# A change to a kernel

A Trainium2 kernel in raw Bass. Each change is traced through the code before it is run; then its result is given, and at the end why.

## The inputs

From the reference program:

~~~python
D_MODEL = 1024
BATCH = 1
SEQ = 512
DEPTH = 1
CHUNK = 64
GMLP_BLOCK = 128
GMLP_WIDTH = D_MODEL
GMLP_GROUPS = 8
GMLP_GROUP_DIM = GMLP_WIDTH // GMLP_GROUPS
MLSTM_HEADS = 4
MLSTM_HEAD_DIM = 256
MLSTM_WIDTH = MLSTM_HEADS * MLSTM_HEAD_DIM
CONV_K = 4
FFN_DIM = 4 * D_MODEL
EPS = 1e-6
OFF_U = 0
OFF_V = OFF_U + GMLP_WIDTH
OFF_Q = OFF_V + GMLP_WIDTH
OFF_K = OFF_Q + MLSTM_WIDTH
OFF_MV = OFF_K + MLSTM_WIDTH
OFF_O = OFF_MV + MLSTM_WIDTH
OFF_I = OFF_O + MLSTM_WIDTH
OFF_F = OFF_I + MLSTM_HEADS
OFF_GA = OFF_F + MLSTM_HEADS
OFF_GB = OFF_GA + D_MODEL
IN_COLS = OFF_GB + D_MODEL
_first_inputs = first_inputs
_narrow_inputs = first_inputs
DEPTH_2 = 2
HEAD_DIM = 64
A_HEADS = 4
DILATED_PATTERNS = ((128, 1), (512, 4), (2048, 16))
WIN_BLOCK = 64
B_HEADS = 8
MLA_Q_LORA = 384
MLA_KV_LORA = 256
MLA_NOPE = 64
MLA_ROPE = 32
MLA_V = 64
ROPE_THETA = 10000.0
C_HEADS = 4
DIFF_QK = 32
DIFF_V = 64
D_FF = 2816
QUERY_BLOCK = 128
NEG_INF = -1e30
def setup_inputs(seed=0):
    out = dict(first_inputs(seed))
    for name, value in second_inputs(seed + 1).items():
        if name != "x":
            out[name + "_2"] = value
    return out
def setup_inputs(seed=0):
    import zlib
    import numpy as np
    out = dict(_drawn_inputs(seed))
    spreads = {}
    factors = {'conv_b': 6.487,
     'ffn1_norm_2': 8.0,
     'mix_norm_2': 8.0,
     'mla_q_norm_2': 8.0,
     'mla_w_uq_2': 5.788,
     'mla_kv_norm_2': 8.0,
     'diff_lambda_q1_2': 8.0,
     'diff_lambda_k1_2': 8.0,
     'diff_lambda_q2_2': 8.0,
     'diff_lambda_k2_2': 8.0,
     'diff_head_norm_2': 41.789,
     'ffn2_norm_2': 8.0,
     'final_norm_2': 8.061}
    for name, (base, spread) in spreads.items():
        noise = np.random.default_rng([zlib.crc32(name.encode()), seed]).standard_normal(out[name].shape)
        drawn = base * np.exp(spread * noise) if base else spread * noise
        out[name] = __import__('jax').numpy.asarray(drawn.astype(out[name].dtype))
    for name, factor in factors.items():
        out[name] = (out[name] * factor).astype(out[name].dtype)
    return out
~~~

## The kernel

This version passes the check below. Parts that the changes do not touch are left out, as marked.

~~~python
import math
from contextlib import ExitStack
import numpy as np
import concourse.bass as bass
from concourse import mybir
F32 = mybir.dt.float32
I32 = mybir.dt.int32
ACT = mybir.ActivationFunctionType
ALU = mybir.AluOpType
AX_X = mybir.AxisListType.X
P = 128
S = 512
ST = S // P
D = 1024
# ... lines 15 to 76 left out
    for layer in range(LAYERS):
# ... lines 78 to 80 left out
    for name, layer, n, groups in phases:
# ... lines 82 to 156 left out
def turn_uses():
# ... lines 158 to 161 left out
    for layer in range(LAYERS):
        for n in range(ATT_STEPS + 7):
# ... lines 164 to 167 left out
            if pair_ending(n - 4) is not None:
                use((layer, "norm", pair_ending(n - 4)), "act")
# ... lines 170 to 179 left out
def build(nc: bass.Bass, A: dict, out: bass.AP):
    with ExitStack() as ctx:
# ... lines 182 to 184 left out
        def sem(name):
            if name not in names:
                names[name] = ctx.enter_context(nc.semaphore(name))
            return names[name]
        h = sb("h", [P, DT, S])
        xn = sb("xn", [P, DT, S])
        ring = sb("ring", [P, RING, SLOT_UNITS * UNIT])
        cols = sb("cols", [P, N_COLS])
        rs = sb("rs", [P, S])
        consts = sb("consts_sb", [P, N_CONSTS, P])
        stat = sb("stat", [P, 64])
        mod = sb("mod", [P, 48])
        arena = sb("arena", [P, 33792])
        ps = ctx.enter_context(nc.psum_tensor("ps", [P, 8, S], F32))
        ident, swap, ones = consts[:, IDENT, :], consts[:, SWAP, :], consts[:, ONES, :]
        def part(at, tiles, width=S):
            return arena[:, at:at + tiles * width].rearrange("p (t s) -> p t s", t=tiles)
        merged = part(0, 8)
        qf = part(4096, 8)
        kf = part(8192, 8)
        mv = part(12288, 4, D)
        so = part(16384, 8)
        tmp = part(20480, 4)
        first_sq = part(4096, 8)
        neg_m = part(22528, 4)
        e_mt = part(24576, 4)
        def cell_w(hd, j):
            at = (30720, 32000, 26624, 28672)[hd] + (0, 512, 896, 1152)[j]
            return arena[:, at:at + S - j * P]
        v_tok = part(4096, 4, D)
        first_v = part(8192, 2, 4 * S)
        gu = kf
        ws_t = part(12288, GROUPS, P)
        bs_row = part(13312, GROUPS, P)
        mix_base = part(14336, GROUPS, P)
        hid1 = part(0, FF_TILES)
        rows = arena[0:4, 26624:26624 + 8 * S].rearrange("p (t s) -> p t s", t=8)
        wif = arena[:, 0:DT * 36].rearrange("p (k m) -> p k m", k=DT)
        gate_b = sb("gate_b", [4, 2])
        gain_a = stat[:, 48:56]
        r_col = stat[:, 56:60]
        eps_col = stat[:, 0:1]
        c_row = arena[:, 15360:16384]
        gain1 = stat[:, 8:16]
        gain2 = stat[:, 16:24]
        x1_t = arena[:, 22528:26624].rearrange("p (j q s) -> p j q s", j=4, q=4)
        gate1 = arena[:, 32768:33536].rearrange("p (b s) -> p b s", b=3)
        a_col = stat[:, 24:40].rearrange("p (t h) -> p t h", t=ST)
        mv_mean = stat[:, 40:56].rearrange("p (t h) -> p t h", t=ST)
        ssq = sb("ssq", [P, S])
        nrm = sb("nrm", [P, 3, ST])
        bn = sb("bn", [P, ST, 2, 6])
        bn_mv = sb("bn_mv", [P, ST, 2])
        cell_rows = nc.dram_tensor("cell_rows", (HEADS, 2, S), F32, kind="Internal").ap()
        hid2 = part(0, F_TILES)
        hid_t = arena[:, 11264:19712].rearrange("p (j q s) -> p j q s", j=3, q=F_HALF)
        xn_t = arena[:, 19712:23808].rearrange("p (j q s) -> p j q s", j=4, q=4)
        rq = arena[:, 23808:24320]
        square_of = part(27392, 2)
        gate_w = arena[:, 26624:27392].rearrange("p (b s) -> p b s", b=3)
        gate_out = arena[:, 14336:15104].rearrange("p (b s) -> p b s", b=3)
        up_w = sb("up_w", [P, 1, S])
        hid1_t = arena[:, 16384:25600].rearrange("p (j q s) -> p j q s", j=3, q=12)
        xn1_t = [arena[:, at:at + 4 * HALF].rearrange("p (q s) -> p q s", q=4) for at in (25600, 27392, 28416)]
        sums = arena[:, 29696:33792].rearrange("p (c w) -> p c w", c=2)
        proj = part(0, 14)
        v_ac = part(7168, ST)
        v_b = part(9216, ST)
        q_b = part(11264, B_HEADS)
        k_b = part(15360, B_HEADS)
        probs = part(19456, 6)
        mixed = [proj[:, 10, :], proj[:, 11, :], proj[:, 12, :], arena[:, 26624:27136], proj[:, 7, :], proj[:, 8, :],
                 proj[:, 13, :], proj[:, 6, :]]
        qr = xn[:, 2:4, :]
        def prob(unit):
            return probs[:, unit % 8, :] if unit % 8 < 6 else qr[:, unit % 2, :]
        def bias_a(n):
            if n == 3:
                return proj[:, Q_IN:Q_IN + 2, :]
            at = (4, 6, 0)[WINDOW_AT[n]]
            return xn[:, at:at + 2, :]
        head_tmp = xn[:, 4:6, :]
        spread_inv = proj[:, 4:6, :]
        dist = part(24576, ST)
        cos_t = arena[:, 28672:29184]
        sin_t = arena[:, 29184:29696]
        lam_in = sb("lam_in", [P, LAYERS, 4, 32])
        lam_w = sb("lam_w", [P, 32])
        lam_s = sb("lam_s", [P, 4])
        pos_i = arena[:, 28416:28416 + S + ST].bitcast(I32)
        probs_t = [arena[:, at:at + ST * S].rearrange("p (t s) -> p t s", t=ST) for at in (29696, 31744, 0, 22528)]
        minima = sb("minima", [P, 8])
        sums_p = sb("sums_p", [P, 2, 2, ST])
        inv_p = sb("inv_p", [P, 2, 2, ST])
        other = sb("other", [P, 2, 3, ST])
        def sums_of(chunk_number):
            if chunk_number >= FIRST_PAIRS:
                return sums[:, chunk_number % 2, :]
            at = ((16384, 18432) if chunk_number < 8 else (12288, 30720))[chunk_number % 2]
            return arena[:, at:at + 4 * S]
        def summed(chunk_number, product):
            if chunk_number < FIRST_PAIRS:
                return sem("pool_summed"), 4 * chunk_number + "dcbf".index(product) + 1
            return sem("summed"), chunk_number - FIRST_PAIRS + 1
        def gate_of(number):
            if SEVENS[number][0] == "out2":
                return gate_out
            return gate1 if number < FIRST_PAIRS else gate_w
        def out_t(j, q):
            at = 7168 + HALF * (3 * q + j) if 3 * q + j < 8 else 4608 if q == 2 else 11264 + HALF * j
            return arena[:, at:at + HALF]
        def chunk(name, c, it, per_it, layer):
            at = CHUNK_AT[name, it * per_it + c]
            return at % RING, at // RING + layer * (LAYER_CHUNKS // RING)
        def bank(name, t, it, per_it, layer):
            at = TILE_AT[name, it * per_it + t]
            return at % BANKS, at // BANKS + layer * (LAYER_TILES // BANKS)
        def wait(eng, name, value):
            if not (isinstance(value, int) and value <= 0):
                eng.wait_ge(sem(name), value)
        def wait_chunk(pe, name, c, it=0, per_it=0, layer=0):
            slot, before = chunk(name, c, it, per_it, layer)
            pe.wait_ge(sem(f"landed{slot}"), 16 * before + 16)
        def wait_bank(pe, name, t, it=0, per_it=0, layer=0):
            b, before = bank(name, t, it, per_it, layer)
            wait(pe, f"evacuated{b}", before)
        def wait_evacuated(eng, name, t, it=0, per_it=0, layer=0):
            b, before = bank(name, t, it, per_it, layer)
            eng.wait_ge(sem(f"evacuated{b}"), before + 1)
        def evacuated_count(name, t, layer=0):
            b, before = bank(name, t, 0, 0, layer)
            return sem(f"evacuated{b}"), before + 1
        def evacuated(name, t):
            return sem(f"evacuated{TILE_AT[name, t] % BANKS}")
        def bank_ap(name, t, layer=0):
            return ps[:, TILE_AT[name, t] % BANKS + (BANKS if name in ("mix", "uq", "turn", "uk", "uv") else 0), :]
        def joins(n):
            return sum(1 for m in range(n) if step(m)[0] == "C")
        def turn_bank(key):
            return ps[:, TURN_BANKS[TURN[key][0] % 3], :]
        def wait_turn_bank(pe, key):
            at = TURN[key][0]
            if at > 2:
                engine, n = TURN_READS[at - 3]
                pe.wait_ge(sem(f"turns_{engine}"), n + 1)
        def wait_turned(eng, key):
            eng.wait_ge(sem("turned"), TURN[key][0] + 1)
        def wait_turn_read(eng, key):
            _, engine, n = TURN[key]
            eng.wait_ge(sem(f"turns_{engine}"), n + 1)
        def last_turn(layer, j, u):
            return max((k for k in TURN if k[:2] == (layer, "turn") and k[3] == u and pair_of(k[2]) == j),
                       key=lambda k: TURN[k][0])
        def steps(eng, total, per_body, body, peel=0):
            full = total // per_body
            for it in range(full):
                body(it, range(per_body))
            if total % per_body:
                body(full, range(total % per_body))
        def wait_tile(eng, name, u, it=0, layer=0):
            K, upc, total, per = SHAPES[name]
            it, u = it + u // per, u % per
            unit = u * K + K - 1
            if (unit + 1) % upc == 0:
                slot, before = chunk(name, unit // upc, it, per * K // upc, layer)
                eng.wait_ge(sem(f"used{slot}"), before + 1)
# ... lines 351 to 354 left out
        def pe_product(pe, name, moving, layer=0, between=None):
# ... lines 356 to 375 left out
        def pe_token_product(pe, name, half, tile_base, layer=0, between=None):
# ... lines 377 to 391 left out
        def wait_token_tile(eng, name, half, st, layer=0, halves=2):
# ... lines 393 to 479 left out
        def _(pool):
# ... lines 481 to 513 left out
            for hd in range(HEADS):
                for which, places in enumerate((neg_m, e_mt)):
                    row = cell_rows[hd:hd + 1, which, :].to_broadcast([P, S])
# ... lines 517 to 532 left out
            def bias(layer, n):
# ... lines 534 to 536 left out
                every = dist[:, n % ST:n % ST + 1, :].to_broadcast([P, 2, S])
                nc.gpsimd.tensor_tensor(bias_a(n), bias_a(n), every, ALU.add).then_inc(sem("biases"), 1)
# ... lines 539 to 569 left out
        def _(pe):
# ... lines 571 to 680 left out
            def spread_rows(st):
                if st == 1:
                    pe.wait_ge(sem("rows_ready"), 1)
                    pe.wait_ge(sem("pair_taken"), FIRST_PAIRS)
                    for i in range(ST):
                        mm = nc.tensor.matmul(ps[:, 7, i * HEADS:(i + 1) * HEADS], rows[:, 2, i * P:(i + 1) * P],
                                              ident[0:HEADS, 0:HEADS], start=True, stop=True)
# ... lines 688 to 812 left out
            def end_turn(place, blocks, done=True):
                half, st = place
                at = end_bank(half, st)
                for block in blocks:
                    u = END_TILES[half][block]
                    mm = nc.tensor.transpose(ps[:, at, block * P:(block + 1) * P], xn[:, u, st * P:(st + 1) * P], ident)
# ... lines 819 to 832 left out
            def end_last():
# ... lines 834 to 838 left out
                end_sums(square_of[:, 0, :])
                pe.wait_ge(sem("sq_made"), end_squares + 8)
                end_sums(square_of[:, 1, :], last=True).then_inc(sem("nrm_sum"), 1)
# ... lines 842 to 871 left out
            for layer in range(LAYERS):
# ... lines 873 to 928 left out
                            elif final:
                                mm.then_inc(sem("first_tokens"), 1)
                token_pair(0)
                token_pair(1)
                pe.wait_ge(sem("pair_taken"), SEVEN_AT["in_v", layer, 0] + 1)
                pe.wait_ge(sem("q_normed"), Q_TILES * layer + Q_TILES)
                pe_product(pe, "uq", lambda k: proj[:, Q_IN + k, :], layer, turn_queries)
                pe.wait_ge(sem("kv_normed"), KV_TILES * layer + KV_TILES)
                wait_chunk(pe, "ukv", 0, layer=layer)
                slot = chunk("ukv", 0, 0, 0, layer)[0]
                for t in range(4):
                    wait_bank(pe, "uk", t, layer=layer)
                    for k in range(KV_TILES):
                        w = ring[:, slot, (t * KV_TILES + k) * UNIT:(t * KV_TILES + k + 1) * UNIT]
                        mm = nc.tensor.matmul(bank_ap("uk", t), w, proj[:, KV_IN + k, :], start=(k == 0),
                                              stop=(k == KV_TILES - 1))
                    mm.then_inc(sem("uk_tile"), 1)
                for t in range(ST):
                    wait_bank(pe, "uv", t, layer=layer)
                    for k in range(KV_TILES):
                        w = ring[:, slot, (8 + 4 * k) * UNIT:(12 + 4 * k) * UNIT]
                        mm = nc.tensor.matmul(bank_ap("uv", t), proj[:, KV_IN + k, t * P:(t + 1) * P], w,
                                              start=(k == 0), stop=(k == KV_TILES - 1))
                    mm.then_inc(sem("uv_tile" if t < ST - 1 else f"used{slot}"), 1)
                def scores(n):
                    kind, g, i = step(n)
                    if n == 0:
                        pe.wait_ge(sem("projected"), 14 * layer + 14)
                        wait_evacuated(pe, "turn", 1, layer=layer)
                        for t in range(ST):
                            wait_evacuated(pe, "uv", t, layer=layer)
                        pe.wait_ge(sem("v_scaled"), layer + 1)
                    if n > 1:
                        name = "exps" if step(n - 2)[0] == "B" else "minima"
                        pe.wait_ge(sem(name), UNITS_2 * layer + 2 * (n - 2) + 2)
                    if kind == "B" and i == 0 and g == 0:
                        pe.wait_ge(sem("zeros"), 4 * layer + 4)
                        pe.wait_ge(sem("k_placed"), 16 * B_HEADS * (layer + 1))
                        pe.wait_ge(sem("q_placed"), 16 * B_HEADS * (layer + 1))
                    qs = slice(i * P, (i + 1) * P)
                    for u in range(2):
                        if kind == "A":
                            r = slice(64 * u, 64 * u + 64)
                            q, k = proj[r, QA_IN + g, qs], proj[r, KA_IN + g, :]
                        elif kind == "C":
                            r = slice(64 * (g % 2) + 32 * u, 64 * (g % 2) + 32 * u + 32)
                            q, k = proj[r, QC_IN + g // 2, qs], proj[r, KC_IN + g // 2, :]
                        else:
                            q, k = q_b[:, 2 * g + u, qs], k_b[:, 2 * g + u, :]
                        mm = nc.tensor.matmul(ps[:, 2 * (n % 2) + u, :], q, k, start=True, stop=True)
                    mm.then_inc(sem("scores"), 1)
                def turn(n):
                    kind, _, i = step(n)
                    for u in ((i % 2,) if kind == "C" else (0, 1)):
                        unit = 2 * n if kind == "C" else 2 * n + u
                        if kind == "C":
                            pe.wait_ge(sem("joined"), 16 * layer + joins(n) + 1)
                        else:
                            pe.wait_ge(sem("exps"), UNITS_2 * layer + unit + 1)
                        wait_turn_bank(pe, (layer, "turn", n, u))
                        for kt in range(ST):
                            mm = nc.tensor.transpose(turn_bank((layer, "turn", n, u))[:, kt * P:(kt + 1) * P],
                                                     prob(unit)[:, kt * P:(kt + 1) * P], ident)
                        mm.then_inc(sem("turned"), 1)
                def weigh(j):
                    kind, g = PAIRS[j]
                    wait(pe, "mixed", 8 * layer + j)
                    for u in range(2):
                        wait_turn_read(pe, last_turn(layer, j, u))
                    for kt in range(ST):
                        for u in range(2):
                            if kind == "A":
                                v = v_ac[:, kt, 64 * (2 * g + u):64 * (2 * g + u) + 64]
                            elif kind == "C":
                                v = v_ac[:, kt, 256 + 64 * (g - 1 + u):256 + 64 * (g - 1 + u) + 64]
                            else:
                                v = v_b[:, kt, 64 * (2 * g + u):64 * (2 * g + u) + 64]
                            mm = nc.tensor.matmul(ps[64 * u:64 * u + 64, 6, :], v, probs_t[2 * (j % 2) + u][:, kt, :],
                                                  start=(kt == 0), stop=(kt == ST - 1))
                    mm.then_inc(sem("weighed"), 1)
# ... lines 1009 to 1018 stand in the diff
                    wait_turn_bank(pe, (layer, "head", c))
                    nc.tensor.matmul(turn_bank((layer, "head", c)), consts[:, HEAD_ONES, :], head_tmp[:, 0, :],
                                     start=True, stop=True).then_inc(sem("turned"), 1)
                for n in range(ATT_STEPS + 7):
                    if n < ATT_STEPS:
                        scores(n)
                    if 0 <= n - 3 < ATT_STEPS:
                        turn(n - 3)
                    if pair_ending(n - 4) is not None:
                        weigh(pair_ending(n - 4))
                    if head_pair(n - 7) is not None:
                        head_sums(head_pair(n - 7))
                for p in range(DOWN_PAIRS):
                    seven("out2", layer, p, UP_QUADS, out2_operand,
                          (lambda product, quad: (sem("out_sums"), 4 * layer + quad + 1)) if p == 0 else None,
                          "aefdcbg" if p == 0 else "aebdgcf", by_quads=p == 0)
                ffn("b", 3 * layer + 2, layer)
            end_last()
        @block.scalar
        def _(act):
            def take_first(number):
                act.wait_ge(sem("pair_a"), number + 1)
                wait(act, "pair_taken", number)
                nc.scalar.activation(gate_of(number)[:, 2, :], ps[:, 4 * half_of(number) + 3, 0:HALF], ACT.Copy)\
                    .then_inc(sem("first_taken"), 1)
            def first_pairs(name, places, function, used=None):
                n = dict(FIRST_PRODUCTS)[name]
                for p in range(n):
                    number = SEVEN_AT[name, 0, p]
                    take_first(number)
                    act.wait_ge(sem("pair_taken"), number + 1)
                    if used is not None:
                        wait(act, used, 2 * p - 2)
                    made = (gate1[:, 0:2, :].rearrange("p o s -> p (o s)"), up_w[:, 0, :])
                    for i in range(2):
                        nc.scalar.activation(places(2 * p + i), made[i], function).then_inc(sem("first_read"), 1)
            nc.scalar.preload_act_table(ACT.Silu)
            for t, engine in FIRST_SQUARES:
                if engine == "act":
                    act.wait_ge(sem(f"in_x{t // 4}"), 16)
                    nc.scalar.activation(first_sq[:, t, :], h[:, t, :], ACT.Square).then_inc(sem("first_sq_act"), 1)
            act.wait_ge(sem("in_c"), 16)
            nc.scalar.activation(c_row, c_row, ACT.Silu).then_inc(sem("c_act"), 1)
            nc.scalar.preload_act_table_set("natural_log_exp_and_others")
            act.wait_ge(sem("eps_set"), 1)
            act.wait_ge(sem("first_sum"), 1)
            nc.scalar.activation(rs[:, :], ps[:, 6, :], ACT.Ln, bias=eps_col, scale=1.0 / D)
            act.drain()
            nc.scalar.activation(rs[:, :], rs[:, :], ACT.Exp, scale=-0.5).then_inc(sem("first_root"), 1)
            for k in range(DT):
                act.wait_ge(sem("gain_col"), k + 1)
                act.wait_ge(sem("normed"), k + 1)
                nc.scalar.activation(xn[:, k, :], xn[:, k, :], ACT.Identity, bias=mod[:, k:k + 1],
                                     scale=gain1[:, k:k + 1]).then_inc(sem("xn1"), 1)
            def gelu_tiles(half):
                for st in range(ST):
                    t = ST * half + st
                    if t == ST - 1:
                        act.wait_ge(sem("v_first"), 1)
                    else:
                        wait_token_tile(act, "v", half, st)
                    nc.scalar.activation(v_tok[:, st, half * S:(half + 1) * S], bank_ap("v", t), ACT.Gelu_apprx_tanh)\
                        .then_inc(evacuated("v", t), 1)
            nc.scalar.preload_act_table(ACT.Gelu_apprx_tanh)
            gelu_tiles(0)
            nc.scalar.preload_act_table_set("natural_log_exp_and_others")
            act.wait_ge(sem("f_abs"), 1)
            nc.scalar.activation(rows[:, 2, :], rows[:, 2, :], ACT.Exp, scale=-1.0)
            act.drain()
            nc.scalar.activation(rows[:, 2, :], rows[:, 2, :], ACT.Ln, bias=1.0).then_inc(sem("f_log"), 1)
            act.wait_ge(sem("lam_dots"), 2 * LAYERS)
            nc.scalar.activation(lam_s[:, :], lam_s[:, :], ACT.Exp).then_inc(sem("lam_exp"), 1)
            act.wait_ge(sem("m_rows"), 1)
            nc.scalar.activation(rows[:, 5, :], rows[:, 5, :], ACT.Exp, scale=-1.0).then_inc(sem("rows_ready"), 1)
            gelu_tiles(1)
            act.wait_ge(sem("v_var"), 1)
            nc.scalar.activation(nrm[:, 2, :], nrm[:, 1, :], ACT.Sqrt).then_inc(sem("v_root"), 1)
            first_pairs("u", lambda t: gu[:, t, :], ACT.Gelu_apprx_tanh)
            first_pairs("ga", lambda t: tmp[:, t % 4, :], ACT.Sigmoid, "ga_used")
            first_pairs("o", lambda t: so[:, t, :], ACT.Sigmoid)
# ... lines 1099 to 1169 left out
            for p in range(DOWN_PAIRS):
# ... lines 1171 to 1177 left out
                for i, u in enumerate((p, p + 4)):
                    at = SQUARES["a", 0] + 4 * p + 2 * i
                    first, second = (xn[:, 3, :], xn[:, 7, :]) if p < 3 else (square_of[:, 0, :], square_of[:, 1, :])
# ... lines 1181 to 1197 left out
            def ffn(tag, layer, gain):
# ... lines 1199 to 1215 left out
                for p in range(DOWN_PAIRS):
                    take_first(SEVEN_AT["down_" + tag, layer, p])
                    base = SQUARES[("m", layer) if tag == "a" else ("a", layer + 1)]
                    if (tag, layer, p) == ("b", LAYERS - 1, DOWN_PAIRS - 1):
                        for i, u in enumerate((p + 4, p)):
                            act.wait_ge(sem("h_made"), DT * (at + 1) + 2 * p + i + 1)
                            act_square(act, base + 2 * p + i, square_of[:, i, :], h[:, u, :])
# ... lines 1223 to 1225 left out
                    for i, u in enumerate((p, p + 4)):
                        act_square(act, base + 2 * p + i, square_of[:, i, :], h[:, u, :])
# ... lines 1228 to 1230 left out
            for layer in range(LAYERS):
                ffn("a", layer, gain_of("mix", layer))
                def square_in(name, t):
                    act.wait_ge(sem("projected"), 14 * layer + t + 1)
                    q = SQUARES[name, layer] + t - (KV_IN if name == "kv" else Q_IN)
                    act_square(act, q, square_of[:, t % 2, :], proj[:, t, :])
# ... lines 1237 to 1276 left out
                def exps(n):
                    kind, g, i = step(n)
                    j = pair_of(n)
                    for u in range(2):
# ... lines 1281 to 1283 left out
                        if kind == "C":
                            total = sums_p[:, j % 2, g % 2, i:i + 1] if u == 0 else other[:, g % 2, 0, i:i + 1]
                        else:
                            total = sums_p[:, j % 2, u, i:i + 1]
# ... lines 1288 to 1290 left out
                def turned(n):
# ... lines 1292 to 1296 left out
                    nc.scalar.activation(dst, turn_bank((layer, "turn", n, 0)).rearrange("p (t s) -> p t s", t=ST), ACT.Copy)\
                        .then_inc(sem("turns_act"), 1)
                def spread(j):
                    wait_turned(act, (layer, "norm", j))
                    wait(act, "mixed", 8 * layer + j - 1)
                    nc.scalar.activation(spread_inv[:, j % 2, :], turn_bank((layer, "norm", j)), ACT.Copy)\
# ... lines 1303 to 1306 left out
                def head_root(c):
                    wait_turned(act, (layer, "head", c))
                    nc.scalar.activation(head_tmp[:, 1, :], turn_bank((layer, "head", c)), ACT.Ln, bias=eps_col,
# ... lines 1310 to 1324 left out
                for p in range(DOWN_PAIRS):
# ... lines 1326 to 1328 left out
                    for i, u in enumerate((p, p + 4)):
                        act_square(act, SQUARES["b", layer] + 2 * p + i, square_of[:, i, :], h[:, u, :])
# ... lines 1331 to 1340 left out
        def _(dve):
# ... lines 1342 to 1371 left out
            def two(ap):
                return ap.rearrange("p (o s) -> p o s", o=1).to_broadcast([P, 2, HALF])
# ... lines 1374 to 1508 left out
            nc.vector.reciprocal(nrm[:, 1, :], nrm[:, 0, :]).then_inc(sem("v_var"), 1)
# ... lines 1510 to 1515 left out
            for g in range(GROUPS):
                dve.wait_ge(sem("mix_tile"), g + 1)
                base = mix_base[:, g:g + 1, :].to_broadcast([P, ST, P])
# ... lines 1519 to 1599 left out
            def cell_out(hd):
# ... lines 1601 to 1613 left out
                nc.vector.reciprocal(e_mt[:, hd, :], e_mt[:, hd, :]).then_inc(sem("cell_recip"), 1)
# ... lines 1615 to 1693 left out
            for p in range(DOWN_PAIRS):
# ... lines 1695 to 1711 left out
                for i in range(2):
                    at = SQUARES["a", 0] + 4 * p + 2 * i
                    first, second = (xn[:, 3, :], xn[:, 7, :]) if p < 3 else (square_of[:, 0, :], square_of[:, 1, :])
# ... lines 1715 to 1745 left out
            pos_r, turns = square_of[:, 0, :], square_of[:, 1, :]
# ... lines 1747 to 1793 left out
            def ffn(tag, layer, idx):
# ... lines 1795 to 1831 left out
                for p in range(DOWN_PAIRS):
# ... lines 1833 to 1848 left out
                    for i in range(2):
                        dve_add_square(dve, base + 2 * p + i, square_of[:, i, :])
            for layer in range(LAYERS):
# ... lines 1852 to 1859 left out
                def add_in(name, t):
                    q = SQUARES[name, layer] + t - (KV_IN if name == "kv" else Q_IN)
                    dve_add_square(dve, q, square_of[:, t % 2, :])
                for p in range(IN_PAIRS):
                    number = SEVEN_AT["in", layer, p]
                    if p == 0:
                        row("m")
                    elif p == 5:
                        rope(proj[:, PE_IN, :], 3 * layer + 1, 4 * half_of(number) + 3, square_of[:, 0, :])\
                            .then_inc(sem("roped"), 1)
                    take_pair_of_tiles(number)
                    next_sums(SEVEN_CHUNK_AT["in", layer, 0] + p + 2)
                    if p == 0:
                        wait_root("m")
                        for st in range(ST):
                            at = nc.vector.tensor_tensor_reduce(rq[:, 0:P], rs[:, st * P:(st + 1) * P], ident, 1.0, 0.0,
                                                                ALU.mult, ALU.add, r_col[:, st:st + 1])
                            dve.drain()
                    dve.drain()
                    for t, made in ((2 * p, first_tile()), (2 * p + 1, up_w[:, 0, :])):
                        by = {QC_IN: ("q_c", 0), QC_IN + 1: ("q_c", 1), QA_IN: ("q_a", 0), QA_IN + 1: ("q_a", 1)}.get(t)
                        by = cols[:, COL1[by[0]] + by[1]:COL1[by[0]] + by[1] + 1] if by is not None else 1.0
                        nc.vector.scalar_tensor_tensor(proj[:, t, :], made, by, rs[:, :], ALU.mult, ALU.mult)\
                            .then_inc(sem("projected"), 1)
                    dve.drain()
                    if p == 1:
                        for t in range(Q_TILES):
                            add_in("q", t)
                    elif p == 2:
                        row("q")
                        for t in range(KV_IN, KV_IN + KV_TILES):
                            add_in("kv", t)
                        wait_root("q")
                        for t in range(Q_TILES):
                            nc.vector.scalar_tensor_tensor(proj[:, Q_IN + t, :], proj[:, Q_IN + t, :], col("qn", t), rq,
                                                           ALU.mult, ALU.mult).then_inc(sem("q_normed"), 1)
                        dve.drain()
                    elif p == 3:
                        row("kv")
                        wait_root("kv")
                        for t in range(KV_TILES):
                            nc.vector.scalar_tensor_tensor(proj[:, KV_IN + t, :], proj[:, KV_IN + t, :], col("kvn", t), rq,
                                                           ALU.mult, ALU.mult).then_inc(sem("kv_normed"), 1)
                for t in range(2):
                    take_pair_of_tiles(SEVEN_AT["in_v", layer, t])
                    dve.drain()
                    for n in range(2):
                        for half, made in ((0, gate_w[:, n, :]), (1, up_w[:, 0, side(n)])):
                            last = nc.vector.tensor_scalar(v_ac[:, t + 2 * n, side(half)], made,
                                                           r_col[:, t + 2 * n:t + 2 * n + 1], None, ALU.mult)
                    if t:
                        last.then_inc(sem("v_scaled"), 1)
                    dve.drain()
                for t in range(2):
                    b = BANKS + bank("turn", t, 0, 0, layer)[0]
                    rope(qr[:, t, :], 3 * layer + 2 + t, b, square_of[:, t, :]).then_inc(evacuated("turn", t), 1)
                def least(n):
                    kind, g, i = step(n)
                    dve.wait_ge(sem("scores"), ATT_STEPS * layer + n + 1)
                    if n == 3:
                        dve.wait_ge(sem("q_placed"), 16 * B_HEADS * (layer + 1))
                    for u in range(2):
                        unit = 2 * n + u
                        src, out_min = ps[:, 2 * (n % 2) + u, :], minima[:, unit % 8:unit % 8 + 1]
                        if kind == "A":
                            a = A_STEPS.index(n)
                            dve.wait_ge(sem("biases"), 2 * ST * layer + a + 1)
                            last = nc.vector.tensor_tensor_reduce(prob(unit), src, bias_a(a)[:, u, :],
                                                                  SLOPES[2 * (2 * g + u)], 3.0e38, ALU.add, ALU.min, out_min)
                        elif kind == "C":
                            last = nc.vector.tensor_tensor_reduce(prob(unit), src, dist[:, i, :],
                                                                  SLOPES[2 * g + 1], 3.0e38, ALU.add, ALU.min, out_min)
                        else:
                            last = nc.vector.tensor_reduce(out_min, src, AX_X, ALU.max, negate=True)
                        last.then_inc(sem("minima"), 1)
                def join(n):
                    _, g, i = step(n)
                    dve.wait_ge(sem("exps"), UNITS_2 * layer + 2 * n + 2)
                    one = sums_p[:, pair_of(n) % 2, g % 2, i:i + 1]
                    total, inv, by = (other[:, g % 2, x, i:i + 1] for x in range(3))
                    nc.vector.reciprocal(inv, total)
                    dve.drain()
                    nc.vector.scalar_tensor_tensor(by, one, col("neg_lam"), inv, ALU.mult, ALU.mult)
                    dve.drain()
                    first, second = prob(2 * n), prob(2 * n + 1)
                    nc.vector.scalar_tensor_tensor(first, second, by, first, ALU.mult, ALU.add).then_inc(sem("joined"), 1)
                def invert(j, n):
                    dve.wait_ge(sem("exps"), UNITS_2 * layer + 2 * n + 2)
                    nc.vector.reciprocal(inv_p[:, j % 2, :, :], sums_p[:, j % 2, :, :]).then_inc(sem("inverted"), 1)
                def turned(n):
                    kind, g, i = step(n)
                    if kind == "C" and i % 2 == 0:
                        return
                    wait_turned(dve, (layer, "turn", n, 1))
                    dst = probs_t[2 * (pair_of(n) % 2) + (g % 2 if kind == "C" else 1)][:, :, i * P:(i + 1) * P]
                    nc.vector.tensor_copy(dst, turn_bank((layer, "turn", n, 1)).rearrange("p (t s) -> p t s", t=ST))\
                        .then_inc(sem("turns_dve"), 1)
                def mix(j):
                    dve.wait_ge(sem("weighed"), 8 * layer + j + 1)
                    wait_turn_read(dve, (layer, "norm", j))
                    nc.vector.tensor_tensor(mixed[MIX_ORDER[j]], ps[:, 6, :], spread_inv[:, j % 2, :], ALU.mult)\
                        .then_inc(sem("mixed"), 1)
                def out_sums(q):
                    low, high = mixed[OUT_ROWS[q]], mixed[OUT_ROWS[q + 4]]
                    b11, b12, b21, b22 = (t[:, half:half + HALF] for t in (low, high) for half in (0, HALF))
                    t3, t2, t4 = (out_t(j, q) for j in range(3))
                    dve.drain()
                    nc.vector.tensor_tensor(t3, b22, b12, ALU.subtract)
                    dve.drain()
                    nc.vector.tensor_tensor(b12, b12, b11, ALU.subtract)
                    dve.drain()
                    nc.vector.tensor_tensor(t2, b22, b12, ALU.subtract)
                    dve.drain()
                    nc.vector.tensor_tensor(t4, b21, t2, ALU.subtract).then_inc(sem("out_sums"), 1)
                def head_norm(c):
                    dve.wait_ge(sem("head_root"), 2 * layer + c + 1)
                    nc.vector.scalar_tensor_tensor(mixed[6 + c], mixed[6 + c], col("head"),
                                                   head_tmp[:, 1, :], ALU.mult, ALU.mult).then_inc(sem("heads_normed"), 1)
                for n in range(ATT_STEPS + 9):
                    if n < ATT_STEPS:
                        least(n)
                    if 0 <= n - 1 < ATT_STEPS and step(n - 1)[0] == "C":
                        join(n - 1)
                    if pair_ending(n - 1) is not None:
                        invert(pair_ending(n - 1), n - 1)
                    if 0 <= n - 3 < ATT_STEPS:
                        turned(n - 3)
                    if pair_ending(n - 5) is not None:
                        mix(pair_ending(n - 5))
                    if head_pair(n - 9) is not None:
                        head_norm(head_pair(n - 9))
                    if n - ATT_STEPS in OUT_SUMS_AT:
                        out_sums(OUT_SUMS_AT.index(n - ATT_STEPS))
                    if n - ATT_STEPS in (3, 6):
                        next_sums(SEVEN_CHUNK_AT["out2", layer, (n - ATT_STEPS) // 3 - 1])
                dve.drain()
                out0 = SEVEN_CHUNK_AT["out2", layer, 0]
                for p in range(DOWN_PAIRS):
                    take_pair_of_tiles(SEVEN_AT["out2", layer, p])
                    dve.drain()
                    made = gate_out[:, 0:2, :].rearrange("p o s -> p (o s)")
                    nc.vector.tensor_tensor(h[:, p, :], h[:, p, :], made, ALU.add).then_inc(sem("h_mixed"), 1)
                    nc.vector.tensor_tensor(h[:, p + 4, :], h[:, p + 4, :], up_w[:, 0, :], ALU.add)\
                        .then_inc(sem("h_mixed"), 1)
                    if p < DOWN_PAIRS - 1:
                        next_sums(out0 + p + 2)
                    quad_sums(3 * layer + 2, p)
                    if p == DOWN_PAIRS - 1:
                        next_sums(out0 + p + 2)
                    for i in range(2):
                        dve_add_square(dve, SQUARES["b", layer] + 2 * p + i, square_of[:, i, :])
                ffn("b", layer, 3 * layer + 3)
            dve.wait_ge(sem("nrm_sum"), N_LAST + 1)
            nc.vector.tensor_scalar(nrm[:, 0, :], ps[:, end_bank(0, 3), 0:ST], 1.0 / D, EPS, ALU.mult, ALU.add)
            dve.drain()
            nc.vector.reciprocal(nrm[:, 1, :], nrm[:, 0, :]).then_inc(sem("nrm_recip"), 1)
            dve.wait_ge(sem("nrm_root"), N_LAST + 1)
            for n, (place, engine) in enumerate(END_BANKS):
                if engine == "dve":
                    dve.wait_ge(sem("end_turned"), n + 1)
                    nc.vector.tensor_scalar(end_row(*place), ps[:, end_bank(*place), :], nrm[:, 2, place[1]:place[1] + 1], None,
                                            ALU.mult).then_inc(sem("result_dve"), 1)
def columns(v):
    return np.ascontiguousarray(v.reshape(-1, P).T)
def units(w, order, upc):
    K = w.shape[0] // P
    w = w[:, order].reshape(K, P, -1, P).transpose(2, 0, 1, 3).reshape(-1, upc, P, P)
    return np.ascontiguousarray(w.transpose(0, 2, 1, 3).reshape(-1, P, upc * P))
def quads(w, pairs, groups):
    K = w.shape[0] // P
    t = w.reshape(K, P, -1, P).transpose(0, 2, 1, 3)
    chunks = np.zeros((len(pairs) * len(groups), P, 16 * P), np.float32)
# ... lines 2032 to 2036 left out
    K = w.shape[0] // P
    return np.ascontiguousarray(w.reshape(K // 4, 4, P, S).transpose(0, 2, 1, 3).reshape(-1, P, 4 * S))
def lay_out(x):
# ... lines 2040 to 2043 left out
    every = np.arange(D)
# ... lines 2045 to 2047 left out
    A["w_u"] = quads(w_in[:, every], [(2 * p, 2 * p + 1) for p in range(4)], UP_QUADS)
    A["w_qk"] = quads(w_in[:, 2 * D + np.arange(2 * D)], [(2 * p, 2 * p + 1) for p in range(8)], UP_QUADS)
    A["w_mv"] = np.concatenate([wide(w_in[:, 4 * D + n * S:4 * D + (n + 1) * S]) for n in range(2)])
    A["w_o"] = quads(w_in[:, 5 * D + every], [(2 * p, 2 * p + 1) for p in range(4)], UP_QUADS)
    A["w_ga"] = quads(w_in[:, 6 * D + 8 + every], [(2 * p, 2 * p + 1) for p in range(4)], UP_QUADS)
    A["w_gb"] = quads(w_in[:, 7 * D + 8 + every], [(2 * p, 2 * p + 1) for p in range(4)], UP_QUADS)
# ... lines 2054 to 2058 left out
    A["w_out1"] = units(f["w_out"][0], every, 16)
# ... lines 2060 to 2065 left out
        for layer in range(LAYERS):
# ... lines 2067 to 2081 left out
    for layer in range(LAYERS):
# ... lines 2083 to 2105 left out
    for layer in range(LAYERS):
# ... lines 2107 to 2138 left out
    got = r.results[0]["out_t"].reshape(P, 2, ST, DT // 2, P)
# ... lines 2140 to 2144 left out
~~~

## The check

Each version is built for the chip and then run in the instruction-level simulator with its race detector on. The run must end, and the outputs must be finite and agree with the reference within bounds. A version can fail by a data race, a semaphore race, a deadlock, NaN or inf, wrong values, a read of memory that it has not written, or a refusal by the build. The simulator fills memory that was never written with NaN and refuses most reads of bytes that still belong to an earlier tile.

## Change 1, to the kernel above

~~~diff
--- before.py
+++ after.py
@@ -1009,10 +1009,8 @@
                     pe.wait_ge(sem("inverted"), 8 * layer + j + 1)
                     wait_turn_bank(pe, (layer, "norm", j))
                     for i in range(ST):
-                        for u in range(2):
-                            mm = nc.tensor.matmul(turn_bank((layer, "norm", j))[64 * u:64 * u + 64, i * P:(i + 1) * P],
-                                                  inv_p[:, j % 2, u, i:i + 1].to_broadcast([P, 64]), ident,
-                                                  start=True, stop=True)
+                        every = inv_p[:, j % 2, :, i:i + 1].to_broadcast([P, 2, 64])
+                        mm = nc.tensor.transpose(turn_bank((layer, "norm", j))[:, i * P:(i + 1) * P], every, ident)
                     mm.then_inc(sem("turned"), 1)
                 def head_sums(c):
                     pe.wait_ge(sem("head_sq"), 2 * layer + c + 1)
~~~

### Trace

1. The single hunk is in the PE block that spreads the inverted sums. For each `i` in 0..3, two matmuls are replaced by one `nc.tensor.transpose`. Each old matmul wrote 64 partitions of `turn_bank((layer, "norm", j))` from `inv_p[:, j % 2, u, i:i + 1].to_broadcast([P, 64])`. The new output is all 128 partitions of columns `i * P:(i + 1) * P`. The new data operand is `every`, of shape [P, 2, 64]. Semaphores `inverted`, `turned` and the turn bank wait are untouched.

2. Operand shape. `inv_p = sb("inv_p", [P, 2, 2, ST])` has 16 floats per partition. With j = 5 and i = 2, `inv_p[:, 1, :, 2:3]` is [128, 2, 1] and starts at float 1*8 + 2 = 10. Its `u` step is 4. Broadcast makes it [128, 2, 64] with steps 4 and 0, so it reads floats 10 and 14. At j%2 = 1 and i = 3 it reads 11 and 15, the last float of the tensor. At j = 0 and i = 0 it reads 0 and 4. All lie inside the row, and the partition comes from dim 0 with a step of one row. It is in bounds.

3. Does the single instruction compute the same map? The Trainium skill (TensorE, PE-mode transpose) gives `out = in.T @ identity`. Flattened column m = 64u + w of `every` holds inv[s, u, i] for every w. Thus out[64u + w, s] = inv[s, u, i]. The old form gave out[64u + w, s] = sum over k of inv[k, u, i] * ident[k, s], which is inv[s, u, i] as well. Rows 0..63 get u = 0 and rows 64..127 get u = 1, matching the way `weigh` writes `ps[64 * u:64 * u + 64, 6, :]`. The order of the two dims is therefore right; a [64, 2] order would have interleaved the heads.

4. Is the operand legal for the PE? Data and `ident` are F32 in SBUF, and the output is F32 in PSUM. The stationary side has 2 * 64 = 128 columns, the array limit, and the moving `ident` is 128 by 128. The output is 128 fp32 columns at byte 512i, so the last ends at 2048 in one bank. The kernel already transposes F32 through `prob(unit)` with the same identity. A step of 0 in the stationary operand was present in the removed matmul. The one new feature is a second free dim in a transpose's data operand against a two-dim output. The skill describes operands as start address with step and count pairs up to 4-D, so the hardware form holds it. Whether the builder compares ranks is not shown in the printed lines; element counts agree, 128 by 128.

5. Could the PSUM flags lose data? The old matmuls each had `start=True, stop=True`. Four fp32 transposes go to disjoint columns 0..127, 128..255, 256..383 and 384..511. Nothing accumulates into another's columns, and a clear touches bits, not bytes. The skill notes that packed transposes in one bank are fine for that reason. The 2-byte pairing warning covers 1- and 2-byte elements, so it does not reach F32. The full [P, S] bank is written before `spread` copies it.

6. Who writes the data first? `invert(j, n)` runs `nc.vector.reciprocal(inv_p[:, j % 2, :, :], ...)` with `.then_inc(sem("inverted"), 1)`, writing all 8 floats. PE waits `8 * layer + j + 1`, so for layer 1 and j = 0 it waits for 9. Both `u` values come from that one instruction, so reading them together adds no new dependence. For kind C, u stands for `g % 2`, and both are covered before the pair ends.

7. Completion. `mm.then_inc(sem("turned"), 1)` still follows the loop and hangs on the i = 3 transpose: one increment per norm key, as before. The skill states that MATMULs complete in program order, and a transpose is a MATMUL, so transposes 0..2 have landed when it fires. `spread` waits through `wait_turned(act, (layer, "norm", j))`. The later reuse of `inv_p` by j + 2 follows later steps: `exps` for that pair needs scores issued after this norm on PE, and `scores` increments on in-order PE work. Merging instructions does not weaken that chain.

8. Could the pass-through transpose bring different values or NaN? It moves each word instead of summing products with zeros, so the values are at least as close to the reciprocals. Another partition's NaN has no new route. `every` is a local name, rebuilt in each trip, and no other printed PE line depends on it.

9. Weighing: values, coverage, bank and semaphore counts close. The riskiest new access is the [P, 2, 64] stationary read of `inv_p`, closed for ordering by `pe.wait_ge(sem("inverted"), 8 * layer + j + 1)` and for values by step 3. The residue is a builder shape check on a three-dim transpose operand, which no printed line establishes. The forecast is a pass.

Verdict before the run: it passes the check (chance of passing: 82 in 100).

### Result

The version was refused by the build.

~~~text
AssertionError: matmul: the stationary operand (lhsT) lowers to [[16, 128], [4, 2], [0, 64]], which must be a [K, M] pattern with exactly one free dimension (got 3 dims including the partition dim); slice or rearrange lhsT so its free dims merge (the compiler back end: "RHS AP can only have one free dimension")
  line 2135, in kernel: build(nc, aps, out)
  line 569, in build: @block.tensor
  line 1026, in _: weigh(pair_ending(n - 4))
  line 1013, in weigh: mm = nc.tensor.transpose(turn_bank((layer, "norm", j))[:, i * P:(i + 1) * P], every, ident)
~~~

## Trying a fix

The build refuses the stationary operand `every`. In the pattern [[16, 128], [4, 2], [0, 64]], 16 is the row of `inv_p`, 4 its step over `u` (ST), and 0 the broadcast over 64 columns. Steps 4 and 0 cannot merge, so two free dimensions remain where one is allowed. Step 9 left such a check open; step 4 wrongly took the general operand form as enough. The new `every` line set this off. Keeping one transpose per `i` needs 128 stored columns with one step. `up_w` holds ST * P floats and no printed attention line uses it; a fresh tensor would need SBUF whose free space is not printed. `invert` can write both heads there, after the previous norm has been read. No other printed operand has this slip.

~~~diff
--- before.py
+++ after.py
@@ -276,5 +276,5 @@
         minima = sb("minima", [P, 8])
         sums_p = sb("sums_p", [P, 2, 2, ST])
-        inv_p = sb("inv_p", [P, 2, 2, ST])
+        inv_w = up_w[:, 0, :].rearrange("p (t s) -> p t s", t=ST)
         other = sb("other", [P, 2, 3, ST])
         def sums_of(chunk_number):
@@ -1010,6 +1010,5 @@
                     wait_turn_bank(pe, (layer, "norm", j))
                     for i in range(ST):
-                        every = inv_p[:, j % 2, :, i:i + 1].to_broadcast([P, 2, 64])
-                        mm = nc.tensor.transpose(turn_bank((layer, "norm", j))[:, i * P:(i + 1) * P], every, ident)
+                        mm = nc.tensor.transpose(turn_bank((layer, "norm", j))[:, i * P:(i + 1) * P], inv_w[:, i, :], ident)
                     mm.then_inc(sem("turned"), 1)
                 def head_sums(c):
@@ -1944,5 +1943,10 @@
                 def invert(j, n):
                     dve.wait_ge(sem("exps"), UNITS_2 * layer + 2 * n + 2)
-                    nc.vector.reciprocal(inv_p[:, j % 2, :, :], sums_p[:, j % 2, :, :]).then_inc(sem("inverted"), 1)
+                    if j:
+                        wait_turned(dve, (layer, "norm", j - 1))
+                    for u in range(2):
+                        total = sums_p[:, j % 2, u, :].rearrange("p (t o) -> p t o", o=1).to_broadcast([P, ST, 64])
+                        last = nc.vector.reciprocal(inv_w[:, :, 64 * u:64 * u + 64], total)
+                    last.then_inc(sem("inverted"), 1)
                 def turned(n):
                     kind, g, i = step(n)
~~~

Each `inv_w[:, i, :]` is 128 adjacent floats, so the stationary operand has one free dimension and the head order stays. `inverted` still counts once per pair, and the wait on the preceding norm protects the single buffer. The last norm is read before `mix` lets `out2` reuse `up_w`. The risks are a left-out use of `up_w` or `inv_p` during attention, and pair endings too close for the new wait. A pass is likely. Chance of passing: 80 in 100.

The patched version passed the check.

The pass confirms that the patch cures the refusal and that the new wait deadlocks nothing; the patched version was not run on a chip. One transpose per `i` stays. Given up are the two buffers that `j % 2` chose between: `invert` now waits for the previous norm. It also writes 512 floats per partition in two reciprocals, where one wrote 8. That `up_w` and `inv_p` have no conflicting use in left-out lines was assumed, and the run bears it out.

## Why change 1 failed

The refusal itself states the deciding rule: a stationary operand is partition plus a single free dimension. Two free dims of more than one element each merge only if the outer step equals the inner step times the inner count, and with a broadcast inside that product is 0. The removed matmuls fixed `u`, so each had only the 64-column broadcast as its free dimension.

On a chip. The build refuses this version, so no program exists and nothing reaches a chip.

The trace in hindsight. Step 4 went wrong. It named the exact place, "a second free dim in a transpose's data operand", then let it through on the general 4-D tensor layout and because "element counts agree, 128 by 128". Matching element counts say nothing about how many free dims remain. Step 2 had already found steps 4 and 0, which cannot merge. The stationary operands in the printed lines (`consts[:, HEAD_ONES, :]`, the `prob(unit)` and ring slices, the removed `to_broadcast([P, 64])`) all give one free dim; that contrast marked the one new form. Step 9 kept the doubt as residue, yet the verdict gave a pass 82 in 100.

Step 7 orders the reuse of `inv_p` by j + 2 through `exps` and `scores`; the patched version does not rest on that chain: its single buffer is reused by j + 1, under its own wait on `turned`. The value map in step 3 is sound.

To carry over. When a change gives a matmul or a transpose a new stationary operand, write that operand as [step, count] pairs and check that its free dims merge into one; a broadcast of step 0 inside a nonzero step does not.
